# A change to a kernel

A Trainium2 kernel in raw Bass. Each change is traced through the code before it is run; then its result is given, and at the end why.

## The inputs

From the reference program:

~~~python
D_MODEL = 1024
BATCH = 1
SEQ = 1024
DEPTH = 1
MEM_LEN = 256
HEAD_DIM = 64
POOL_WINDOWS = (2, 4, 8, 16)
POOL_GROUPS = len(POOL_WINDOWS)
POOL_WIDTH = D_MODEL // 4
POOL_CH = POOL_WIDTH // POOL_GROUPS
SB_WIDTH = D_MODEL // 2
SB_HEADS = SB_WIDTH // HEAD_DIM
MEM_HEADS = 4
MEM_WIDTH = D_MODEL // 4
MEM_HEAD_DIM = MEM_WIDTH // MEM_HEADS
MIX_WIDTH = POOL_WIDTH + SB_WIDTH + MEM_WIDTH
IN_SPLITS = (POOL_WIDTH, POOL_WIDTH, SB_WIDTH, SB_WIDTH, SB_WIDTH, SB_WIDTH, MEM_WIDTH, MEM_WIDTH)
IN_WIDTH = sum(IN_SPLITS)
Q_BLOCK = 128
EPS = 1e-6
DEPTH_2 = 2
N_A = DEPTH_2 // 2
N_B = DEPTH_2 - N_A
CONV_CH = D_MODEL
CONV_W = 3
N_HEADS = D_MODEL // HEAD_DIM
N_KV_HEADS = 4
GROUP = N_HEADS // N_KV_HEADS
WINDOW = 128
BLOCK = 128
ROT_DIM = HEAD_DIM // 4
ROPE_THETA = 500000.0
NEG_INF = -1e30
_drawn_inputs = setup_inputs
def setup_inputs(seed=0):
    out = dict(first_inputs(seed))
    for name, value in second_inputs(seed + 1).items():
        if name != "x":
            out[name + "_2"] = value
    return out
def setup_inputs(seed=0):
    import zlib
    import numpy as np
    out = dict(_drawn_inputs(seed))
    spreads = {}
    factors = {'norm_g': 3.92,
     'mem_norm_g': 8.0,
     'q_norm_g': 8.0,
     'k_norm_g': 8.0,
     'ln_a_2': 2.787,
     'ln_kv_2': 8.0,
     'k_norm_2': 8.0,
     'ln_b_2': 8.0,
     'q_norm_2': 8.0,
     'sinks_2': 64.0}
    for name, (base, spread) in spreads.items():
        noise = np.random.default_rng([zlib.crc32(name.encode()), seed]).standard_normal(out[name].shape)
        drawn = base * np.exp(spread * noise) if base else spread * noise
        out[name] = __import__('jax').numpy.asarray(drawn.astype(out[name].dtype))
    for name, factor in factors.items():
        out[name] = (out[name] * factor).astype(out[name].dtype)
    return out
~~~

## The kernel

This version passes the check below. Parts that the changes do not touch are left out, as marked.

~~~python
import numpy as np
import concourse.bass as bass
from concourse import mybir
from contextlib import ExitStack
F32 = mybir.dt.float32
F32R = mybir.dt.float32r
U32 = mybir.dt.uint32
ACT = mybir.ActivationFunctionType
ALU = mybir.AluOpType
AX = mybir.AxisListType.X
P = 128
D = 1024
KC = D // P
S = 1024
HALF = 512
# ... lines 16 to 20 left out
B_PAIR = 3
B_LAST = 15
B_MEM = 19
B_GATE = 23
# ... lines 25 to 32 stand in the diff
PAIRS = 4
GROUPS = 8
C_ID, C_BLK, C_PERM, C_ONES, C_LATE, C_WIN, C_ZERO, C_NU, C_NO, C_END = (
    0, 128, 256, 384, 512, 640, 896, 1024, 1152, 1280)
V_G1, V_GM, V_GA, V_GKV, V_GB, V_CONV, V_PS, V_QG, V_KG, V_QG2, V_KG2, V_SINK, V_CNT, V_INV, V_EPS, V_END = (
# ... lines 38 to 40 left out
    half, j = (0, 3 - u) if u < 4 else (1, 11 - u)
# ... lines 42 to 60 left out
def acc_count(half, b, late=False):
    return b + 1 - 4 * (half == 1 and late)
def chunk(t, c, cols=slice(None), rows=slice(None)):
    if isinstance(c, int):
        return t[rows, c, cols]
    return t[rows, bass.ds(c, 1), cols].rearrange("p o n -> p (o n)")
class Chain:
    def __init__(self, eng, sem, i, per):
        self.eng, self.sem, self.i, self.per, self.n = eng, sem, i, per, 0
    def link(self, ins):
        self.n += 1
        ins.then_inc(self.sem, 1)
        self.eng.wait_ge(self.sem, self.i * self.per + self.n)
def build(nc, xT, memT, wall, poolw, consts, vecs, rope, out, x2d, kd):
    ctx = ExitStack()
    with ctx:
        ctx.enter_context(nc.sbuf_tensor("arena", [P, 53120], F32))
        def at(name, kb, shape, dt):
            return nc.alloc_sbuf_tensor_at(name, [P] + shape, dt, offset=BASE + int(kb * KB))
        def sem(name):
            return ctx.enter_context(nc.semaphore(name))
        h0h, h0l = at("h0h", 0, [KC, S], F32R), at("h0l", 32, [KC, S], F32R)
        h1h, h1l = at("h1h", 64, [KC, S], F32R), at("h1l", 96, [KC, S], F32R)
        xs = at("xs", 128, [KC, S], F32)
        wraw = at("wraw", 160, [2, KC, P], F32)
        whi, wlo = at("whi", 168, [2, KC, P], F32R), at("wlo", 176, [2, KC, P], F32R)
        rbc = at("rbc", 184, [S], F32)
        cst = at("cst", 188, [C_NU], F32)
        negu, nego = at("negu", 192, [P], F32R), at("nego", 192.5, [P], F32R)
        vec = at("vec", 193, [V_END], F32)
        M2 = 193.5
        xin = at("xin", 64, [KC, S], F32)
        sq0, ss0 = at("sq0", 128, [2, S], F32), at("ss0", 136, [S], F32)
        ybuf = at("ybuf", 64, [KC, S], F32)
# ... lines 95 to 116 left out
        mph, mpl = at("mph", 136, [2, HALF], F32R), at("mpl", 140, [2, HALF], F32R)
        myt = at("myt", 144, [HALF], F32)
        msm = at("msm", 146, [2, 4, 4], F32)
        pw = at("pw", M2 + 12.5, [2, P], F32)
        pp = [at(f"pp{n}", M2 + 4 + 4.25 * n, [16 + S], F32) for n in (0, 1)]
# ... lines 122 to 142 stand in the diff
        s_ps = ps[:, 2:4, :].rearrange("p a (b c) -> p (a b) c", c=2 * P)
        ident, blkones = cst[:, C_ID:C_ID + P], cst[:, C_BLK:C_BLK + P]
        perm, ones = cst[:, C_PERM:C_PERM + P], cst[:, C_ONES:C_ONES + P]
        late = cst.bitcast(U32)[:, C_LATE:C_LATE + P]
        zero = cst[:, C_ZERO:C_ZERO + P]
        win = cst[:, C_WIN:C_WIN + 2 * P]
        sems = {}
        def sig(name):
            if name not in sems:
                sems[name] = ctx.enter_context(nc.semaphore(name))
            return sems[name]
        const_in, x_in = sig("const_in"), [sig(f"x_in{n}") for n in range(4)]
        w_in = [sig("w_in0"), sig("w_in1")]
        w_hi, w_lo = sig("w_hi"), sig("w_lo")
        acc_ready, acc_free = [sig("acc_ready0"), sig("acc_ready1")], [sig("acc_free0"), sig("acc_free1")]
        h_hi, h_lo = sig("h_hi"), sig("h_lo")
# ... lines 159 to 170 left out
        s_ready, s_free, t_masked, max_ready, m_ready, e_ready, den_ready, p_ready = (
            sig("s_ready"), sig("s_free"), sig("t_masked"), sig("max_ready"), sig("m_ready"), sig("e_ready"),
            sig("den_ready"), sig("p_ready"))
        pt_ready, pt_hi, pt_lo, o_ready, o_low, o_sum, o_done = (
            sig("pt_ready"), sig("pt_hi"), sig("pt_lo"), sig("o_ready"), sig("o_low"), sig("o_sum"), sig("o_done"))
        def group_tokens(g):
            if isinstance(g, int):
                return vtok[:, :, g, :]
            return vtok[:, :, bass.ds(g, 1), :].rearrange("p j o d -> p (j o) d")
        def wait(eng, s, v):
            if not isinstance(v, int) or v > 0:
                eng.wait_ge(s, v)
        def apart(eng):
            eng.sem_inc(sig("apart"), 1)
        def block_done(eng, b, late=False, single=False):
            if single:
                wait(eng, acc_ready[0], b + 1)
            else:
                wait(eng, acc_ready[1], acc_count(1, b, late))
        def block_read(eng, b, late=False, single=False):
            wait(eng, acc_free[0], b + 1)
            if not single:
                wait(eng, acc_free[1], acc_count(1, b, late))
        block = ctx.enter_context(nc.Block())
        @block.sync
        def _(sy):
            sy.dma_start(cst[:, :], consts[:, 0:C_NU]).then_inc(const_in, 16)
            sy.dma_start(af[:, 0, 0:2 * P], consts[:, C_NU:C_END]).then_inc(const_in, 16)
            sy.dma_start(vec[:, :], vecs).then_inc(const_in, 16)
            for n in range(4):
                sy.dma_start(xin[:, 2 * n:2 * n + 2, :], xT[:, 2 * n:2 * n + 2, :]).then_inc(x_in[n], 16)
                if n < 2:
                    sy.dma_start(wraw[:, n, :, :].rearrange("p k m -> p (k m)"), wall[n]).then_inc(w_in[n], 16)
            with sy.Fori(1, NBLK // 2) as i:
                for s in range(2):
                    sy.wait_ge(w_lo, 2 * i + s - 1)
                    sy.dma_start(wraw[:, s, :, :].rearrange("p k m -> p (k m)"),
# ... lines 208 to 218 stand in the diff
                sc.wait_ge(w_in[slot], 16 * (rnd + 1))
                block_done(sc, b - 2, late, single)
                sc.activation(whi[:, slot, :, :], wraw[:, slot, :, :], ACT.Copy).then_inc(w_hi, 1)
            def stack_hi(ip, hd):
                own, oth = slice(64 * hd, 64 * hd + 64), slice(64 - 64 * hd, 128 - 64 * hd)
                block_read(sc, raw_block(ip) + 1)
                wait(sc, z_ready, reused(ip, hd))
                sc.activation(qh[hd][own, :], qraw[own, :], ACT.Copy, scale=0.125)
                sc.activation(qh[hd][oth, :], qraw[own, :], ACT.Copy, scale=0.125)
                sc.activation(kst[hd][own, :], kraw[own, :], ACT.Copy).then_inc(qk_hi, 1)
            def values_hi(ip, hd):
                sc.wait_ge(vt_ready, 2 * ip + hd + 1)
                wait(sc, pv_done, reused(ip, hd))
# ... lines 232 to 261 left out
            def softmax_exp(n, sink, t, sm):
                sc.wait_ge(m_ready, n + 1)
                for q in range(4):
                    ins = sc.activation(t[q], t[q], ACT.Exp, bias=sm[:, 0, q:q + 1], accum_out=sm[:, 1, q:q + 1])
                if sink:
                    ins = sc.activation(sm[:, 2, :], sm[:, 2, :], ACT.Exp)
                ins.then_inc(e_ready, 1)
            def probs_hi(n, dst, src):
                sc.wait_ge(pt_ready, n + 1)
                wait(sc, o_ready, n)
                sc.activation(dst, src, ACT.Copy).then_inc(pt_hi, 1)
            def attended_low(n, dst):
                sc.wait_ge(o_ready, n + 1)
                wait(sc, o_done, n)
                sc.activation(dst, ps[64:128, 6, :], ACT.Copy).then_inc(o_low, 1)
# ... lines 277 to 403 left out
            with sc.Fori(0, KC) as c:
# ... lines 405 to 411 left out
                sc.activation(chunk(h0h, c), cy[:, :], ACT.Copy).then_inc(h_hi, 1)
# ... lines 413 to 419 left out
            norm(5, ps[:, 2:4, :].rearrange("p a b -> p (a b)"), rbc[:, :], S, 1.0 / D, r_log, r_ready, 8)
            for k in range(KC):
                sc.activation(h0h[:, k, :], xs[:, k, :], ACT.Copy, scale=vec[:, V_GB + k:V_GB + k + 1]).then_inc(h_hi, 1)
# ... lines 423 to 505 stand in the diff
                    weight_hi(b + 2, b % 2, b // 2 + 1, late=True)
                block_read(sc, b, True)
                sc.dma_start(out[:, c, :], xs[:, c, :]).then_inc(sig("out_done"), 16)
            sc.wait_ge(sig("out_done"), 16 * KC)
        @block.vector
        def _(ve):
            chain = [0]
            def link(ins):
                chain[0] += 1
                ins.then_inc(sig("dve_chain"), 1)
                ve.wait_ge(sig("dve_chain"), chain[0])
            def read_scaled(dst, b, half, r, late=False, single=False):
                width = M if single else HALF
                ve.wait_ge(acc_ready[half], acc_count(half, b, late))
                ve.tensor_tensor(dst, ps[:, half, 0:width], r, ALU.mult).then_inc(acc_free[half], 1)
            def halves(half):
                return slice(HALF * half, HALF * half + HALF)
            def stack_lo(ip, hd):
                own, oth = slice(64 * hd, 64 * hd + 64), slice(64 - 64 * hd, 128 - 64 * hd)
# ... lines 525 to 533 left out
            def softplus_split(i, n):
# ... lines 535 to 538 left out
                ins = ve.scalar_tensor_tensor(e, ps[:, 2 + n % 4, c0:], 0.0, e, ALU.max, ALU.add)
# ... lines 540 to 594 left out
            for k in range(KC):
# ... lines 596 to 601 left out
                else:
                    ve.wait_ge(sq_used, k)
                    ins = ve.tensor_tensor(ss0[:, :], ss0[:, :], sq0[:, k % 2, :], ALU.add)
# ... lines 605 to 697 left out
            for h in range(4):
                own, oth = slice(64 * (h % 2), 64 * (h % 2) + 64), slice(64 - 64 * (h % 2), 128 - 64 * (h % 2))
                for to in (own, oth):
                    ins = ve.tensor_tensor(mkl[to, h, :], km[own, h // 2, :], mkh.bitcast(F32)[own, h, :],
# ... lines 702 to 708 left out
            for c in range(2):
# ... lines 710 to 715 left out
                for p in range(2):
                    own, oth = slice(64 * p, 64 * p + 64), slice(64 - 64 * p, 128 - 64 * p)
                    ins = ve.tensor_tensor(qs[2 * c + p][oth, :], ybuf[own, 2 + c, :],
# ... lines 719 to 747 left out
                    ve.tensor_tensor(sm[:, 1, :], sm[:, 1, :], sm[:, 2, :], ALU.add).then_inc(sig("den_sum"), 1)
# ... lines 749 to 754 left out
            def probs_lo(n, dst, hi, src):
                ve.wait_ge(pt_hi, n + 1)
                ve.tensor_tensor(dst, src, hi, ALU.subtract).then_inc(pt_lo, 1)
# ... lines 758 to 778 left out
            def y_split_lo(c, base):
                ve.wait_ge(h_hi, base + c + 1)
                ve.tensor_tensor(h0l[:, c, :], ybuf[:, c, :], h0h.bitcast(F32)[:, c, :], ALU.subtract).then_inc(h_lo, 1)
# ... lines 782 to 802 left out
            with ve.Fori(0, KC) as c:
# ... lines 804 to 825 left out
                ve.sem_inc(sig("cy_ready"), 1)
                ve.wait_ge(h_hi, 3 * KC + c + 1)
                cc.link(ve.tensor_tensor(chunk(h0l, c), cy[:, :], chunk(h0h.bitcast(F32), c),
                                         ALU.subtract))
                ve.sem_inc(h_lo, 1)
# ... lines 831 to 835 left out
            for k in range(KC):
                ve.wait_ge(h_hi, 5 * KC + k + 1)
                ve.scalar_tensor_tensor(h0l[:, k, :], xs[:, k, :], vec[:, V_GB + k:V_GB + k + 1],
# ... lines 839 to 934 stand in the diff
                                     ALU.add).then_inc(acc_free[half], 1)
        @block.tensor
        def _(pe):
            def project(b, slot, hi, lo, first, last, late=False, single=False, chunks=None):
                width = M if single else HALF
                for step in range(first, last):
                    half, k = divmod(step, KC)
                    if step == 0:
                        pe.wait_ge(w_lo, b + 1)
                    if k == 0:
                        wait(pe, acc_free[half], acc_count(half, b, late) - 1)
                    if chunks is not None and half == 0:
                        pe.wait_ge(chunks[0], chunks[1] + k + 1)
                    cols = slice(width * half, width * half + width)
                    dst = ps[:, half, 0:width]
# ... lines 950 to 1080 left out
            def group_values(n, values, hi, lo, k0):
                pe.wait_ge(pt_lo, n + 1)
                wait(pe, o_done, n)
                for kb in range(k0, 2):
                    pe.matmul(ps[:, 6, :], values(kb), hi[:, kb, :], start=(kb == k0), stop=False)
                    ins = pe.matmul(ps[:, 6, :], values(kb), lo[:, kb, :], start=False, stop=(kb == 1))
                ins.then_inc(o_ready, 1)
# ... lines 1088 to 1120 left out
            pe.wait_ge(h_lo, 3 * KC)
            with pe.Fori(0, KC) as c:
                for m in range(4):
                    project(B_CONV + 4 * c + m, m % 2, h1h, h1l, 0, 16, late=True)
# ... lines 1125 to 1150 stand in the diff
                    for c in range(2):
                        t = P * (2 * q + j)
# ... lines 1153 to 1186 stand in the diff
            out_blocks(B_OUT3, (h_lo, 6 * KC), True)
_NAMES = ["norm_g", "mem_norm_g", "ln_a_2", "ln_kv_2", "ln_b_2"]
def _constants():
    c = np.zeros((P, C_END), np.float32)
# ... lines 1191 to 1208 left out
def _blocks(w):
    w = np.asarray(w).reshape(KC, P, -1, P)
    return w.transpose(2, 1, 0, 3).reshape(-1, P, D)
def _chunks(v):
    return np.asarray(v).reshape(-1, P).T
def kernel(**inputs):
# ... lines 1215 to 1218 left out
    w_in = _blocks(a["w_in"][0])
    order = [4, 8, 12]
    for i, extra in enumerate((0, 1, 20)):
        order += [5 + i, 9 + i, 13 + i, extra]
# ... lines 1223 to 1232 stand in the diff
        vecs[:, 8 * n:8 * n + 8] = _chunks(a[name])
    vecs[:, V_CONV:V_CONV + 24] = a["conv_a_2"][0, :, 0].reshape(3, KC, P).transpose(2, 1, 0).reshape(P, 24)
    vecs[:, V_PS:V_PS + 2] = _chunks(a["pool_scale"][0])
    for col, name in ((V_QG, "q_norm_g"), (V_KG, "k_norm_g"), (V_QG2, "q_norm_2"), (V_KG2, "k_norm_2")):
        vecs[:, col] = np.concatenate([a[name].reshape(64)] * 2)
# ... lines 1238 to 1256 left out
    x2d = nc.dram_tensor("x2_scratch", (P, KC, S), f32, kind="Internal").ap()
    kd = nc.dram_tensor("key_scratch", (2 * P, S), f32, kind="Internal").ap()
# ... lines 1259 to 1261 left out
~~~

## The check

Each version is built for the chip and then run in the instruction-level simulator with its race detector on. The run must end, and the outputs must be finite and agree with the reference within bounds. A version can fail by a data race, a semaphore race, a deadlock, NaN or inf, wrong values, a read of memory that it has not written, or a refusal by the build. The simulator fills memory that was never written with NaN and refuses most reads of bytes that still belong to an earlier tile.

## Change 1, to the kernel above

~~~diff
--- before.py
+++ after.py
@@ -25,8 +25,10 @@
 B_OUT1 = 28
 B_CONV = 36
 B_OUT2 = 68
-B_KV = 76
-B_Q2 = 80
+B_K2 = 76
+B_Q2 = 78
+B_V2 = 80
+B_NEXT = 82
 B_OUT3 = 96
 NBLK = 104
 UNITS = 24
@@ -122,21 +124,20 @@
         sqx, ssx = at("sqx", M2, [S], F32), at("ssx", M2 + 4, [S], F32)
         cv, cy, ctm = at("cv", M2, [S + 2], F32), at("cy", M2 + 4.25, [S], F32), at("ctm", M2 + 8.25, [S], F32)
         k2 = at("k2", M2, [2, S], F32)
-        v2 = at("v2", 128, [2, S], F32)
+        v2 = at("v2", M2, [2, S], F32)
         rtab = at("rtab", 136, [2, S], F32)
         vtok = at("vtok", 144, [8, 4, 64], F32)
         tq = at("tq", 152, [S], F32)
-        kdup = at("kdup", 156, [S], F32)
+        kdup = at("kdup", 100, [S], F32)
         kdh, kdl = at("kdh", 96, [S], F32R), at("kdl", 100, [S], F32R)
         vs2 = at("vs2", 104, [8, P], F32R)
         q2s = [at(f"q2s{h}", 108 + 4 * h, [S], F32R) for h in range(4)]
         qro = at("qro", 128, [2, S], F32)
-        st = at("st", M2, [4, 2 * P], F32)
+        st = [at("st0", M2, [4, 2 * P], F32), at("st1", 156, [4, 2 * P], F32)]
         p2h = at("p2h", M2 + 4, [2, HALF], F32R)
         p2l = at("p2l", M2 + 8, [2, HALF], F32R)
         y2t = at("y2t", 124, [HALF], F32)
-        y2a = at("y2a", 126, [2, P], F32)
-        sm2 = at("sm2", 127, [4, 4], F32)
+        sm2 = at("sm2", 127, [2, 4, 4], F32)
         nsink_p = at("nsinks", M2 + 14, [16], F32)
         ps = ctx.enter_context(nc.psum_tensor("ps", [P, 8, HALF], F32))
         zb = 2
@@ -208,11 +209,32 @@
                                  wall[bass.ds(2 * i + s, 1)].rearrange("o p n -> (o p) n")).then_inc(w_in[s], 16)
         @block.gpsimd
         def _(pool):
-            with pool.Fori(0, NBLK // 2) as i:
+            def weight_lo(s, b):
+                pool.wait_ge(w_hi, b + 1)
+                pool.tensor_tensor(wlo[:, s, :, :], wraw[:, s, :, :], whi.bitcast(F32)[:, s, :, :],
+                                   ALU.subtract).then_inc(w_lo, 1)
+            def keys_lo(g):
+                pool.wait_ge(sig("q_hi01"), g + 1)
+                for q in range(2):
+                    own, oth = slice(64 * q, 64 * q + 64), slice(64 - 64 * q, 128 - 64 * q)
+                    ins = pool.tensor_tensor(q2s[q][oth, :], qro[own, 0, :], q2s[q].bitcast(F32)[own, :],
+                                             ALU.subtract)
+                ins.then_inc(sig("q_lo01"), 1)
+                pool.wait_ge(sig("k2_hi"), g + 1)
+                pool.tensor_tensor(kdl[:, :], kdup[:, :], kdh.bitcast(F32)[:, :], ALU.subtract)\
+                    .then_inc(sig("k2_lo"), 1)
+            with pool.Fori(0, B_NEXT // 2) as i:
                 for s in range(2):
-                    pool.wait_ge(w_hi, 2 * i + s + 1)
-                    pool.tensor_tensor(wlo[:, s, :, :], wraw[:, s, :, :], whi.bitcast(F32)[:, s, :, :],
-                                       ALU.subtract).then_inc(w_lo, 1)
+                    weight_lo(s, 2 * i + s)
+            weight_lo(0, B_NEXT)
+            keys_lo(0)
+            with pool.Fori(0, 3) as g:
+                for j in (1, 2, 3):
+                    weight_lo(j % 2, B_NEXT + 4 * g + j)
+                keys_lo(g + 1)
+                weight_lo(0, B_NEXT + 4 * g + 4)
+            for b in range(B_NEXT + 13, NBLK):
+                weight_lo(b % 2, b)
         @block.scalar
         def _(sc):
             def weight_hi(b, slot, rnd, late=False, single=False):
@@ -423,83 +445,134 @@
             sc.wait_ge(h_lo, 6 * KC)
             sc.wait_ge(sig("x2_out"), 16 * KC)
             sc.dma_start(rtab[:, :, :], rope).then_inc(sig("rope_in"), 16)
-            for b in range(B_KV, B_KV + 4):
-                weight_hi(b + 2, b % 2, b // 2 + 1, late=True)
-            def head_norm(src, k, zs):
+            def head_square(k, b, src):
+                block_read(sc, b, True)
                 wait(sc, sig("rot_done"), k)
-                wait(sc, sig("z_done"), zs)
                 sc.activation(tq[:, :], src, ACT.Square).then_inc(sig("hn_sq"), 1)
-                for half in range(2):
-                    sc.wait_ge(sig("hn_sum"), 2 * k + half + 1)
-                    cols = slice(HALF * half, HALF * half + HALF)
-                    sc.activation(tq[:, cols], ps[:, 7, :], ACT.Ln, bias=vec[:, V_EPS:V_EPS + 1],
-                                  scale=1.0 / 64).then_inc(sig("hn_log"), 1)
+            def head_log(k, half):
+                sc.wait_ge(sig("hn_sum"), 2 * k + half + 1)
+                cols = slice(HALF * half, HALF * half + HALF)
+                sc.activation(tq[:, cols], ps[:, 7, :], ACT.Ln, bias=vec[:, V_EPS:V_EPS + 1],
+                              scale=1.0 / 64).then_inc(sig("hn_log"), 1)
+            def head_exp(k):
                 sc.wait_ge(sig("hn_log"), 2 * k + 2)
                 sc.activation(tq[:, :], tq[:, :], ACT.Exp, scale=-0.5).then_inc(sig("hn_r"), 1)
-            for c in range(2):
-                block_read(sc, B_KV + c, True)
-                head_norm(k2[:, c, :], c, 0)
-            sc.wait_ge(sig("rot_done"), 2)
-            sc.dma_start(kd.rearrange("(c p) t -> p c t", p=P), k2[:, :, :]).then_inc(sig("k_out"), 16)
+            for k in range(4):
+                b = B_K2 + k
+                weight_hi(b + 2, b % 2, b // 2 + 1, late=True)
+                head_square(k, b, (k2, qro)[k // 2][:, k % 2, :])
+                head_log(k, 0)
+                head_log(k, 1)
+                head_exp(k)
+                if k == 2:
+                    sc.dma_start(kd.rearrange("(c p) t -> p c t", p=P), k2[:, :, :]).then_inc(sig("k_out"), 16)
+            weight_hi(B_V2 + 2, 0, B_V2 // 2 + 1, late=True)
+            def keys_in(g):
+                wait(sc, s_ready, GROUPS * (g + 1))
+                for p in range(2):
+                    sc.dma_start(kdup[64 * p:64 * p + 64, :],
+                                 kd[bass.ds(64 * g, 64), :]).then_inc(sig("k_in"), 16)
+            def queries_hi(g, c):
+                wait(sc, s_ready, GROUPS * (g + 1))
+                sc.wait_ge(sig("rot_done"), 2 * g + c + 3)
+                for p in range(2):
+                    own = slice(64 * p, 64 * p + 64)
+                    ins = sc.activation(q2s[2 * c + p][own, :], qro[own, c, :], ACT.Copy)
+                ins.then_inc(sig(("q_hi01", "q_hi23")[c]), 1)
+            def keys_hi(g):
+                sc.wait_ge(sig("k_in"), 32 * g + 32)
+                sc.activation(kdh[:, :], kdup[:, :], ACT.Copy).then_inc(sig("k2_hi"), 1)
+            def values_hi2(g):
+                wait(sc, o_ready, GROUPS * (g + 1))
+                apart(sc)
+                sc.activation(vs2[:, :, 0:64], group_tokens(g), ACT.Copy).then_inc(sig("vg_hi"), 1)
+            def gates(g):
+                sc.wait_ge(sig("z_raw"), g + 1)
+                sc.activation(qro[:, :, :], qro[:, :, :], ACT.Silu).then_inc(sig("z_act"), 1)
+                sc.preload_act_table_set("natural_log_exp_and_others")
+            def next_weights(g, j):
+                weight_hi(B_NEXT + 4 * g + j, j % 2, B_NEXT // 2 + 2 * g + j // 2, late=True)
+            def sink_exp(G, b):
+                softmax_exp(G, True, [st[b % 2][:, q, (P if b % GROUPS == 0 else 0):] for q in range(4)],
+                            sm2[:, b % 2])
+            def sink_norm(G, b):
+                sc.wait_ge(den_ready, G + 1)
+                for q in range(4):
+                    t = st[b % 2][:, q, (P if b % GROUPS == 0 else 0):]
+                    ins = sc.activation(t, t, ACT.Copy, scale=sm2[:, b % 2, 3, q:q + 1])
+                ins.then_inc(p_ready, 1)
+            def block_hi(G, b):
+                k0 = 1 if b % GROUPS == 0 else 0
+                probs_hi(G, p2h[:, k0:, :], ps[:, 4 + k0:6, :])
+            sc.wait_ge(sig("k_out"), 16)
             for q in range(4):
                 sc.wait_ge(sig("v2_turned"), q + 1)
                 sc.activation(vtok[:, 2 * q:2 * q + 2, :, :].rearrange("p j g d -> p (j g d)"),
                               ps[:, 4 + q % 2, :], ACT.Copy).then_inc(sig("v2_copied"), 1)
-            sc.wait_ge(sig("k_out"), 16)
-            def group_hi(g):
-                sc.wait_ge(sig("kd_used"), g + 1)
-                for p in range(2):
-                    sc.dma_start(kdup[64 * p:64 * p + 64, :],
-                                 kd[bass.ds(64 * g, 64), :]).then_inc(sig("k_in"), 16)
-                wait(sc, s_ready, GROUPS * g + GROUPS)
-                sc.wait_ge(sig("k_in"), 32 * g + 32)
-                sc.activation(kdh[:, :], kdup[:, :], ACT.Copy).then_inc(sig("kg_hi"), 1)
-                for q in range(4):
-                    own = slice(64 * (q % 2), 64 * (q % 2) + 64)
-                    sc.wait_ge(sig("rot_done"), 2 * g + q // 2 + 3)
-                    ins = sc.activation(q2s[q][own, :], qro[own, q // 2, :], ACT.Copy)
-                ins.then_inc(sig("qg_hi"), 1)
-                wait(sc, o_ready, GROUPS * g + GROUPS)
-                apart(sc)
-                sc.activation(vs2[:, :, 0:64], group_tokens(g), ACT.Copy).then_inc(sig("vg_hi"), 1)
-            def q_block(g, b, m):
-                block_read(sc, b, True)
-                head_norm(qro[:, m, :], 2 + 2 * g + m, 2 * g)
-            def z_block(b, k):
-                sc.wait_ge(sig("z_raw"), k + 1)
-                sc.activation(tq[:, :], tq[:, :], ACT.Silu).then_inc(sig("z_act"), 1)
-            def proj_act(g, m):
-                b = B_Q2 + 4 * g + m
-                weight_hi(b + 2, m % 2, B_Q2 // 2 + 2 * g + m // 2 + 1, late=True)
-                if m < 2:
-                    q_block(g, b, m)
-                else:
-                    z_block(b, 2 * g + m - 2)
-                    if m == 3:
-                        sc.preload_act_table_set("natural_log_exp_and_others")
-            for m in range(4):
-                proj_act(0, m)
+                if q == 0:
+                    keys_in(0)
+            queries_hi(0, 0)
+            queries_hi(0, 1)
+            keys_hi(0)
+            values_hi2(0)
+            sink_exp(GROUPS, 0)
+            sink_norm(GROUPS, 0)
+            sink_exp(GROUPS + 1, 1)
+            block_hi(GROUPS, 0)
+            sink_norm(GROUPS + 1, 1)
+            sink_exp(GROUPS + 2, 2)
             def attend(g, last):
-                group_hi(g)
-                for n in range(-2, GROUPS):
+                for n in range(GROUPS):
                     G = GROUPS * (g + 1) + n
-                    if n + 2 < GROUPS:
-                        k0 = P if n + 2 == 0 else 0
-                        softmax_exp(G + 2, True, [st[:, q, k0:] for q in range(4)], sm2)
-                    if 0 <= n + 1 < GROUPS:
-                        k0 = 1 if n + 1 == 0 else 0
-                        probs_hi(G + 1, p2h[:, k0:, :], ps[:, 4 + k0:6, :])
-                    if n >= 0:
-                        attended_low(G, y2t[0:64, :])
-                    if not last and n in (2, 4, 6, 7):
-                        proj_act(g + 1, (2, 4, 6, 7).index(n))
+                    more = lambda lag: n + lag < GROUPS or not last
+                    k = 4 + 2 * g + (n - 2) // 2
+                    if not last and n in (2, 4):
+                        head_square(k, B_NEXT + 4 * g + n // 2 - 1, qro[:, n // 2 - 1, :])
+                    if more(1):
+                        block_hi(G + 1, n + 1)
+                    attended_low(G, y2t[0:64, :])
+                    if not last:
+                        if n in (2, 4):
+                            head_log(k, 0)
+                        if n == 4:
+                            head_log(k, 1)
+                            head_exp(k)
+                    if n == 7 and not last:
+                        values_hi2(g + 1)
+                    if more(2):
+                        sink_norm(G + 2, n + 2)
+                    if n == 2 and not last:
+                        head_log(k, 1)
+                        head_exp(k)
+                    if n == 5 and not last:
+                        queries_hi(g + 1, 1)
+                        keys_hi(g + 1)
+                    if n == 7 and not last:
+                        gates(g)
+                    if more(3):
+                        sink_exp(G + 3, n + 3)
+                    if not last and n % 2 == 0:
+                        next_weights(g, n // 2 + 1)
+                    if n == 4 and not last:
+                        keys_in(g + 1)
+                        queries_hi(g + 1, 0)
+                    if last and n in (0, 3, 6):
+                        b = B_NEXT + 13 + n // 3
+                        weight_hi(b, b % 2, b // 2, late=True)
+                    if last and n == 5:
+                        gates(g)
+                    if last and n >= 6:
+                        block_done(sc, B_OUT3 - 1, True)
+                        for c in range(3 * n - 18, 3 * n - 15):
+                            sc.activation(h0h[:, c, :], ybuf[:, c, :], ACT.Copy).then_inc(h_hi, 1)
             with sc.Fori(0, 3) as g:
                 attend(g, False)
             attend(3, True)
-            sc.wait_ge(sig("gated"), 4 * GROUPS)
+            for c in range(6, KC):
+                sc.wait_ge(sig("gated"), 3 + c - 5)
+                sc.activation(h0h[:, c, :], ybuf[:, c, :], ACT.Copy).then_inc(h_hi, 1)
             for c in range(KC):
-                sc.activation(h0h[:, c, :], ybuf[:, c, :], ACT.Copy).then_inc(h_hi, 1)
-            sc.dma_start(xs[:, :, :], x2d).then_inc(sig("x2_in"), 16)
+                sc.dma_start(xs[:, c, :], x2d[:, c, :]).then_inc(sig(f"x2_in{c}"), 16)
             for c in range(KC):
                 b = B_OUT3 + c
                 if b + 2 < NBLK:
@@ -839,96 +912,157 @@
                                         h0h.bitcast(F32)[:, k, :], ALU.mult, ALU.subtract).then_inc(h_lo, 1)
             ve.wait_ge(r_ready, 3)
             ve.wait_ge(sig("x2_out"), 16 * KC)
-            for half in range(2):
-                read_scaled(k2[:, 0, halves(half)], B_KV, half, rbc[:, halves(half)], True)
-            for m in range(1, 4):
-                for half in range(2):
-                    read_scaled((k2, v2)[m // 2][:, m % 2, halves(half)], B_KV + m, half, rbc[:, halves(half)], True)
-            def rotate(x, k, gain, rc):
+            def head_gain(x, k, gain, rc):
                 ve.wait_ge(sig("hn_r"), k + 1)
                 rc(ve.scalar_tensor_tensor(x, x, gain, tq[:, :], ALU.mult, ALU.mult))
                 ve.sem_inc(sig("hn_norm"), 1)
-                for half in range(2):
-                    ve.wait_ge(sig("turned"), 2 * k + half + 1)
-                    rc(ve.tensor_tensor(tq[:, halves(half)], ps[:, 7, :], rtab[:, 1, halves(half)], ALU.mult))
-                    ve.sem_inc(sig("turn_used"), 1)
+            def rotate_sin(k, half):
+                ve.wait_ge(sig("turned"), 2 * k + half + 1)
+                ve.tensor_tensor(tq[:, halves(half)], ps[:, 7, :], rtab[:, 1, halves(half)], ALU.mult)\
+                    .then_inc(sig("turn_used"), 1)
+            def rotate_sum(x, k, rc):
                 rc(ve.tensor_tensor(x, x, rtab[:, 0, :], ALU.mult))
+                ve.wait_ge(sig("turn_used"), 2 * k + 2)
                 rc(ve.tensor_tensor(x, x, tq[:, :], ALU.add))
                 ve.sem_inc(sig("rot_done"), 1)
-            ve.wait_ge(sig("rope_in"), 16)
-            for c in range(2):
-                rotate(k2[:, c, :], c, vec[:, V_KG2:V_KG2 + 1], link)
-            def group_lo(g, rc):
-                ve.wait_ge(sig("kg_hi"), g + 1)
-                rc(ve.tensor_tensor(kdl[:, :], kdup[:, :], kdh.bitcast(F32)[:, :], ALU.subtract))
-                ve.sem_inc(sig("kd_used"), 1)
-                ve.wait_ge(sig("qg_hi"), g + 1)
-                for q in range(4):
+            link(ve.tensor_scalar(vec[:, V_QG2:V_QG2 + 1], vec[:, V_QG2:V_QG2 + 1], 0.125, None, ALU.mult))
+            for k in range(4):
+                x = (k2, qro)[k // 2]
+                for half in range(2):
+                    read_scaled(x[:, k % 2, halves(half)], B_K2 + k, half, rbc[:, halves(half)], True)
+                ve.wait_ge(acc_free[1], acc_count(1, B_K2 + k, True))
+                gain = (V_KG2, V_QG2)[k // 2]
+                head_gain(x[:, k % 2, :], k, vec[:, gain:gain + 1], link)
+                if k == 0:
+                    ve.wait_ge(sig("rope_in"), 16)
+                rotate_sin(k, 0)
+                rotate_sin(k, 1)
+                rotate_sum(x[:, k % 2, :], k, link)
+            ve.wait_ge(sig("k_out"), 16)
+            for m in range(2):
+                for half in range(2):
+                    read_scaled(v2[:, m, halves(half)], B_V2 + m, half, rbc[:, halves(half)], True)
+            def queries_lo(g):
+                ve.wait_ge(sig("q_hi23"), g + 1)
+                for q in (2, 3):
                     own, oth = slice(64 * (q % 2), 64 * (q % 2) + 64), slice(64 - 64 * (q % 2), 128 - 64 * (q % 2))
-                    ins = ve.tensor_tensor(q2s[q][oth, :], qro[own, q // 2, :], q2s[q].bitcast(F32)[own, :],
+                    ins = ve.tensor_tensor(q2s[q][oth, :], qro[own, 1, :], q2s[q].bitcast(F32)[own, :],
                                            ALU.subtract)
-                ins.then_inc(sig("qk2_stack"), 1)
+                ins.then_inc(sig("q_lo23"), 1)
+            def values_lo2(g):
                 ve.wait_ge(sig("vg_hi"), g + 1)
                 ve.tensor_tensor(vs2[:, :, 64:128], group_tokens(g),
                                  vs2.bitcast(F32)[:, :, 0:64], ALU.subtract).then_inc(sig("v2_stack"), 1)
-            def proj_dve(g, m, rc):
-                b = B_Q2 + 4 * g + m
-                if m < 2:
-                    wait(ve, sig("qk2_stack"), g)
-                    for half in range(2):
-                        read_scaled(qro[:, m, halves(half)], b, half, rbc[:, halves(half)], True)
-                    ve.wait_ge(acc_free[1], acc_count(1, b, True))
-                    rotate(qro[:, m, :], 2 + 2 * g + m, vec[:, V_QG2:V_QG2 + 1], rc)
-                else:
-                    k = 2 * g + m - 2
-                    for half in range(2):
-                        read_scaled(tq[:, halves(half)], b, half, rbc[:, halves(half)], True)
-                    ve.wait_ge(acc_free[1], acc_count(1, b, True))
-                    ve.sem_inc(sig("z_raw"), 1)
-                    ve.wait_ge(sig("z_act"), k + 1)
-                    rc(ve.tensor_copy(chunk(ybuf, 2 * g + m - 2), tq[:, :]))
-                    ve.sem_inc(sig("z_done"), 1)
-            link(ve.tensor_scalar(vec[:, V_QG2:V_QG2 + 1], vec[:, V_QG2:V_QG2 + 1], 0.125, None, ALU.mult))
-            ve.wait_ge(sig("k_out"), 16)
-            ve.sem_inc(sig("kd_used"), 1)
-            for m in range(4):
-                proj_dve(0, m, link)
+            def sink_max(G, b, g):
+                softmax_max(G, st[b % 2][:, :, (P if b % GROUPS == 0 else 0):], sm2[:, b % 2], win,
+                            nsink_p[:, bass.ds(4 * g, 4)], G - 1)
+            def sink_sum(G, b):
+                sm = sm2[:, b % 2]
+                ve.wait_ge(e_ready, G + 1)
+                ve.tensor_tensor(sm[:, 1, :], sm[:, 1, :], sm[:, 2, :], ALU.add).then_inc(sig("den_sum"), 1)
+                ve.wait_ge(sig("den_sum"), G + 1 - GROUPS)
+                ve.reciprocal(sm[:, 3, :], sm[:, 1, :]).then_inc(den_ready, 1)
+            def block_lo(G, b):
+                k0 = 1 if b % GROUPS == 0 else 0
+                probs_lo(G, p2l[:, k0:, :], p2h.bitcast(F32)[:, k0:, :], ps[:, 4 + k0:6, :])
+            def block_out(G, g, n):
+                ve.wait_ge(o_low, G + 1)
+                for p in range(2):
+                    ins = ve.tensor_tensor(
+                        ybuf[64 * p:64 * p + 64, bass.ds(2 * g, 2), P * n:P * n + P],
+                        ps[0:64, 6, :].rearrange("d (c p t) -> d p c t", c=2, p=2)[:, p],
+                        y2t[0:64, :].rearrange("d (c p t) -> d p c t", c=2, p=2)[:, p], ALU.add)
+                ins.then_inc(o_done, 1)
+            def next_query(g, m, half):
+                read_scaled(qro[:, m, halves(half)], B_NEXT + 4 * g + m, half, rbc[:, halves(half)], True)
+            def gate_in(b, m, half):
+                read_scaled(qro[:, m, halves(half)], b, half, rbc[:, halves(half)], True)
+            queries_lo(0)
+            ve.wait_ge(sig("v2_copied"), 4)
+            sink_max(GROUPS, 0, 0)
+            values_lo2(0)
+            sink_sum(GROUPS, 0)
+            sink_max(GROUPS + 1, 1, 0)
+            block_lo(GROUPS, 0)
+            sink_sum(GROUPS + 1, 1)
+            sink_max(GROUPS + 2, 2, 0)
             def attend(g, last, rc):
-                group_lo(g, rc)
-                for n in range(-2, GROUPS):
+                for n in range(GROUPS):
                     G = GROUPS * (g + 1) + n
-                    if n + 2 < GROUPS:
-                        k0 = P if n + 2 == 0 else 0
-                        softmax_max(G + 2, st[:, :, k0:], sm2, win, nsink_p[:, bass.ds(4 * g, 4)], G + 2)
-                    if 0 <= n + 1 < GROUPS:
-                        k0 = 1 if n + 1 == 0 else 0
-                        probs_lo(G + 1, p2l[:, k0:, :], p2h.bitcast(F32)[:, k0:, :], ps[:, 4 + k0:6, :])
-                    if n >= 0:
-                        ve.wait_ge(o_low, G + 1)
-                        for p in range(2):
-                            ins = ve.tensor_tensor(
-                                y2a[64 * p:64 * p + 64, :, :],
-                                ps[0:64, 6, :].rearrange("d (c p t) -> d p c t", c=2, p=2)[:, p],
-                                y2t[0:64, :].rearrange("d (c p t) -> d p c t", c=2, p=2)[:, p], ALU.add)
-                        ins.then_inc(o_done, 1)
+                    more = lambda lag: n + lag < GROUPS or not last
+                    k = 4 + 2 * g + (n - 2) // 2
+                    if more(2):
+                        sink_sum(G + 2, n + 2)
+                    if more(1):
+                        block_lo(G + 1, n + 1)
+                    if n + 3 < GROUPS:
+                        sink_max(G + 3, n + 3, g)
+                    if not last and n == 1:
+                        wait(ve, sig("gated"), g)
+                        next_query(g, 0, 0)
+                    if not last and n == 3:
+                        rotate_sin(k, 0)
+                        rotate_sin(k, 1)
+                    if not last and n == 5:
+                        rotate_sin(k, 1)
+                    if not last and n in (3, 5):
+                        rotate_sum(qro[:, n // 2 - 1, :], k, rc)
+                    block_out(G, g, n)
+                    if last:
+                        if n in (1, 2, 4, 5):
+                            if n == 1:
+                                wait(ve, sig("gated"), g)
+                            gate_in(B_OUT3 - 2 + n // 3, n // 3, (n + 1) % 3 % 2 if n < 3 else n - 4)
+                        if n == 5:
+                            ve.wait_ge(acc_free[1], acc_count(1, B_OUT3 - 1, True))
+                            ve.sem_inc(sig("z_raw"), 1)
+                        if n >= 6:
+                            for c in range(3 * n - 18, 3 * n - 15):
+                                y_split_lo(c, 6 * KC)
+                        continue
+                    if n == 1:
+                        next_query(g, 0, 1)
+                    if n in (2, 4):
+                        ve.wait_ge(acc_free[1], acc_count(1, B_NEXT + 4 * g + n // 2 - 1, True))
+                        head_gain(qro[:, n // 2 - 1, :], k, vec[:, V_QG2:V_QG2 + 1], rc)
+                    if n == 3:
+                        next_query(g, 1, 0)
+                        next_query(g, 1, 1)
+                    if n == 4:
+                        rotate_sin(k, 0)
+                    if n == 5:
+                        ve.wait_ge(sig("q_lo01"), g + 2)
+                        gate_in(B_NEXT + 4 * g + 2, 0, 0)
+                        queries_lo(g + 1)
+                        gate_in(B_NEXT + 4 * g + 2, 0, 1)
+                    if n == 6:
+                        ve.wait_ge(sig("q_lo23"), g + 2)
+                        gate_in(B_NEXT + 4 * g + 3, 1, 0)
+                    if n == 7:
+                        values_lo2(g + 1)
+                        gate_in(B_NEXT + 4 * g + 3, 1, 1)
+                        ve.wait_ge(acc_free[1], acc_count(1, B_NEXT + 4 * g + 3, True))
+                        ve.sem_inc(sig("z_raw"), 1)
+                    if n >= 5:
+                        sink_max(G + 3, n + 3, g + 1)
+                    if n == 7:
                         ve.wait_ge(o_done, G + 1)
-                        dst = ybuf[:, bass.ds(2 * g, 2), P * n:P * n + P]
-                        ve.tensor_tensor(dst, dst, y2a[:, :, :], ALU.mult).then_inc(sig("gated"), 1)
-                        ve.wait_ge(sig("gated"), G + 1 - GROUPS)
-                    if n + 2 < GROUPS:
-                        k0 = P if n + 2 == 0 else 0
-                        softmax_norm(G + 2, st[:, :, k0:], sm2, True)
-                    if not last and n in (2, 4, 6, 7):
-                        proj_dve(g + 1, (2, 4, 6, 7).index(n), rc)
+                        ve.wait_ge(sig("z_act"), g + 1)
+                        y = ybuf[:, bass.ds(2 * g, 2), :]
+                        ve.tensor_tensor(y, y, qro[:, :, :], ALU.mult).then_inc(sig("gated"), 1)
             with ve.Fori(0, 3) as g:
-                gc = Chain(ve, sig("group_chain"), g, 13)
+                gc = Chain(ve, sig("group_chain"), g, 6)
                 attend(g, False, gc.link)
                 assert gc.n == gc.per, gc.n
             attend(3, True, link)
+            ve.wait_ge(o_done, 5 * GROUPS)
+            ve.wait_ge(sig("z_act"), 4)
+            for c in range(2):
+                ve.tensor_tensor(ybuf[:, 6 + c, :], ybuf[:, 6 + c, :], qro[:, c, :], ALU.mult).then_inc(sig("gated"), 1)
+            for c in range(6, KC):
+                y_split_lo(c, 6 * KC)
             for c in range(KC):
-                y_split_lo(c, 6 * KC)
-            ve.wait_ge(sig("x2_in"), 16)
-            for c in range(KC):
+                ve.wait_ge(sig(f"x2_in{c}"), 16)
                 for half in range(2):
                     ve.wait_ge(acc_ready[half], acc_count(half, B_OUT3 + c, True))
                     ve.tensor_tensor(xs[:, c, halves(half)], ps[:, half, :], xs[:, c, halves(half)],
@@ -1125,26 +1259,33 @@
             out_blocks(B_OUT2, (h_lo, 3 * KC), True)
             pe.wait_ge(sq_used, 3 * KC)
             norm_sum(ssx, 2)
-            project(B_KV, 0, h1h, h1l, 0, 16, late=True, chunks=(h_lo, 4 * KC))
-            for m in range(1, 4):
-                project(B_KV + m, m % 2, h1h, h1l, 0, 16, late=True)
-            def head_sums(k):
+            def head_sum(k, half):
                 pe.wait_ge(sig("hn_sq"), k + 1)
-                for half in range(2):
-                    wait(pe, sig("hn_log"), 2 * k + half)
-                    wait(pe, sig("turn_used"), 2 * k)
-                    pe.matmul(ps[:, 7, :], blkones, tq[:, HALF * half:HALF * half + HALF], start=True,
-                              stop=True).then_inc(sig("hn_sum"), 1)
-            def partners(k, x):
+                wait(pe, sig("hn_log"), 2 * k + half)
+                wait(pe, sig("turn_used"), 2 * k)
+                pe.matmul(ps[:, 7, :], blkones, tq[:, HALF * half:HALF * half + HALF], start=True,
+                          stop=True).then_inc(sig("hn_sum"), 1)
+            def partners(k, x, half):
                 pe.wait_ge(sig("hn_norm"), k + 1)
-                for half in range(2):
-                    wait(pe, sig("turn_used"), 2 * k + half)
-                    pe.matmul(ps[:, 7, :], perm, x[:, HALF * half:HALF * half + HALF], start=True,
-                              stop=True).then_inc(sig("turned"), 1)
-            for c in range(2):
-                head_sums(c)
-                partners(c, k2[:, c, :])
-            block_read(pe, B_KV + 3, True)
+                wait(pe, sig("turn_used"), 2 * k + half)
+                pe.matmul(ps[:, 7, :], perm, x[:, HALF * half:HALF * half + HALF], start=True,
+                          stop=True).then_inc(sig("turned"), 1)
+            project(B_K2, 0, h1h, h1l, 0, 16, late=True, chunks=(h_lo, 4 * KC))
+            for k in range(4):
+                b = B_K2 + k + 1
+                hi, lo = ((h1h, h1l), (h0h, h0l), (h0h, h0l), (h1h, h1l))[k]
+                x = (k2, qro)[k // 2][:, k % 2, :]
+                chunks = (h_lo, 5 * KC) if k == 1 else None
+                project(b, b % 2, hi, lo, 0, 6, late=True, chunks=chunks)
+                head_sum(k, 0)
+                project(b, b % 2, hi, lo, 6, 9, late=True, chunks=chunks)
+                head_sum(k, 1)
+                project(b, b % 2, hi, lo, 9, 14, late=True)
+                partners(k, x, 0)
+                project(b, b % 2, hi, lo, 14, 16, late=True)
+                partners(k, x, 1)
+            project(B_V2 + 1, 1, h1h, h1l, 0, 16, late=True)
+            block_read(pe, B_V2 + 1, True)
             for q in range(4):
                 wait(pe, sig("v2_copied"), q - 1)
                 for j in range(2):
@@ -1153,34 +1294,70 @@
                         a = 256 * j + P * c
                         ins = pe.transpose(ps[:, 4 + q % 2, a:a + P], v2[:, c, t:t + P], ident)
                 ins.then_inc(sig("v2_turned"), 1)
-            for m in range(4):
-                project(B_Q2 + m, m % 2, h0h, h0l, 0, 16, late=True, chunks=(h_lo, 5 * KC) if m == 0 else None)
-                if m < 2:
-                    head_sums(2 + m)
-                    partners(2 + m, qro[:, m, :])
-            plan = {0: [(0, 0, 6)], 1: [(0, 6, 12)], 2: [(0, 12, 16), (1, 0, 2)], 3: [(1, 2, 9)],
-                    4: [(1, 9, 16)], 5: [(2, 0, 10)], 6: [(2, 10, 16)], 7: [(3, 0, 16)]}
+            def block_scores(G, b):
+                b = b % GROUPS
+                k0, keys = (P, slice(0, P)) if b == 0 else (0, slice(P * b - P, P * b + P))
+                group_scores(G, lambda q: q2s[q][:, P * b:P * b + P], (kdh[:, keys], kdl[:, keys]), k0)
+            def block_turn(G, b):
+                k0 = 1 if b % GROUPS == 0 else 0
+                group_turn(G, st[b % 2][:, :, P * k0:], k0)
+            def group_split(g):
+                pe.wait_ge(sig("q_lo01"), g + 1)
+                pe.wait_ge(sig("q_lo23"), g + 1)
+                pe.wait_ge(sig("k2_lo"), g + 1)
+            group_split(0)
+            block_scores(GROUPS, 0)
+            block_scores(GROUPS + 1, 1)
+            block_turn(GROUPS, 0)
+            block_scores(GROUPS + 2, 2)
+            ends = (0, 9, 17, 26, 34, 43, 52, 60, 64)
+            last_ends = (0, 6, 11, 16, 22, 27, 32, 32, 32)
+            def beside(g, a, z, last=False):
+                while a < z:
+                    m, e = a // 16, min(z, 16 * (a // 16 + 1))
+                    project((B_OUT3 - 2 if last else B_NEXT + 4 * g) + m, m % 2, h0h, h0l, a % 16, e - 16 * m, late=True)
+                    a = e
             def attend(g, last):
-                pe.wait_ge(sig("qk2_stack"), g + 1)
-                for n in range(-2, GROUPS):
+                for n in range(GROUPS):
                     G = GROUPS * (g + 1) + n
-                    if n + 2 < GROUPS:
-                        b = n + 2
-                        k0, keys = (P, slice(0, P)) if b == 0 else (0, slice(P * b - P, P * b + P))
-                        group_scores(G + 2, lambda q: q2s[q][:, P * b:P * b + P], (kdh[:, keys], kdl[:, keys]), k0)
-                    if 0 <= n + 1 < GROUPS:
-                        k0 = 1 if n + 1 == 0 else 0
-                        group_turn(G + 1, st[:, :, P * k0:], k0)
-                    if n >= 0:
-                        if n == 0:
-                            pe.wait_ge(sig("v2_stack"), g + 1)
-                        group_values(G, lambda kb: vs2[:, n - 1 + kb, :], p2h, p2l, 1 if n == 0 else 0)
-                    if not last and n >= 0:
-                        for m, a, z in plan[n]:
-                            project(B_Q2 + 4 * (g + 1) + m, m % 2, h0h, h0l, a, z, late=True)
-                            if z == 16 and m < 2:
-                                head_sums(2 + 2 * (g + 1) + m)
-                                partners(2 + 2 * (g + 1) + m, qro[:, m, :])
+                    k = 4 + 2 * g + (n - 2) // 2
+                    x = qro[:, max(n // 2 - 1, 0) % 2, :]
+                    if n + 1 < GROUPS or not last:
+                        block_turn(G + 1, n + 1)
+                    if n == 0:
+                        pe.wait_ge(sig("v2_stack"), g + 1)
+                    group_values(G, lambda kb: vs2[:, n - 1 + kb, :], p2h, p2l, 1 if n == 0 else 0)
+                    if n + 3 < GROUPS:
+                        block_scores(G + 3, n + 3)
+                    if last:
+                        beside(g, last_ends[n], last_ends[n + 1], True)
+                        continue
+                    a, z = ends[n], ends[n + 1]
+                    if n == 2:
+                        head_sum(k, 0)
+                        beside(g, a, a + 4)
+                        head_sum(k, 1)
+                        beside(g, a + 4, z)
+                    elif n == 3:
+                        partners(k, x, 0)
+                        beside(g, a, a + 3)
+                        partners(k, x, 1)
+                        beside(g, a + 3, z)
+                    elif n == 4:
+                        head_sum(k, 0)
+                        beside(g, a, a + 2)
+                        head_sum(k, 1)
+                        beside(g, a + 2, z - 2)
+                        partners(k, x, 0)
+                        beside(g, z - 2, z)
+                    else:
+                        if n == 5:
+                            partners(k, x, 1)
+                        beside(g, a, z)
+                    if n == 5:
+                        group_split(g + 1)
+                    if n >= 5:
+                        block_scores(G + 3, n + 3)
             with pe.Fori(0, 3) as g:
                 attend(g, False)
             attend(3, True)
@@ -1223,10 +1400,12 @@
     order += [21, 16, 17, 18]
     rows = np.concatenate([np.arange(0, 256), np.arange(768, 1024), np.arange(256, 768)])
     conv = _blocks(a["w_in_a_2"][0]).reshape(4, KC, P, D)[[1, 2, 0, 3]].transpose(1, 0, 2, 3).reshape(-1, P, D)
-    qz = _blocks(a["w_in_b_2"][0]).reshape(2, 4, 2, P, D).transpose(1, 0, 2, 3, 4).reshape(-1, P, D)
+    qz = _blocks(a["w_in_b_2"][0])
+    kv = _blocks(a["w_kv_2"])
+    beside = [n + m for g in range(3) for n in (2 * g + 2, 8 + 2 * g) for m in range(2)] + [14, 15]
     wall = np.concatenate([w_in[order], _blocks(a["w_mem_kv"][0]), w_in[[19, 2, 3, 22, 23]],
-                           _blocks(a["w_out"][0][rows]), conv, _blocks(a["w_out_a_2"][0]), _blocks(a["w_kv_2"]),
-                           qz, _blocks(a["w_out_b_2"][0])])
+                           _blocks(a["w_out"][0][rows]), conv, _blocks(a["w_out_a_2"][0]), kv[:2], qz[:2],
+                           kv[2:], qz[beside], _blocks(a["w_out_b_2"][0])])
     assert wall.shape == (NBLK, P, D)
     vecs = np.zeros((P, V_END), np.float32)
     for n, name in enumerate(_NAMES):
~~~

### Trace

1. The diff, in order.
- Blocks become K2=76, Q2=78, V2=80, NEXT=82, OUT3=96.
- `v2` moves to M2, `kdup` to 100 KB (onto `kdl`), `st` becomes two tiles (M2 and 156), `sm2` gains a slot, `y2a` goes.
- Pool takes `keys_lo` (`q_lo01`, `k2_lo`) between weight splits.
- Scalar: head norms split, `sink_norm` now on Scalar (`p_ready`), `gates`, staggered weights, early `h0h` copies, per-chunk `x2_in`.
- Vector: same regrouping, `gate_in`, `block_out` into `ybuf`, Chain per 6.
- Tensor: interleaved K/Q/V projections, `ends`, `last_ends`, `beside` (banks 0/1, 7).
- Host: order of `wall`.

2. Memory. Does `kdup` over `kdl`, inside `h1l` (96 to 128 KB), destroy live bytes? `keys_in(0)` follows `v2_turned` 1, and the transposes follow `block_read(pe, B_V2 + 1, True)`, so the `h1l` reads are over. Later, `keys_in(g+1)` waits `s_ready` 8(g+2), which needs `block_scores` of b=7, issued at n=4. The subtraction is elementwise in place after `k2_hi`. `v2` (M2 to M2+8) over `k2` waits `k_out` 16; `st0` over `v2` waits `v2_copied` 4. `st1` at 156 to 160 KB lies in old `xs`, whose copy out is covered by `x2_out`. All closed.

3. Weights. Does Pool split each block once, in order? It does 0..81, then 82; g=0 gives 83, 84, 85, 86; g=2 gives 91, 92, 93, 94; then 95..103. Scalar: 78..81, 82 at round 41, `next_weights` j=1..4 at n=0, 2, 4, 6 (83..86 for g=0), then 95, 96, 97 at n=0, 3, 6 of the last group, then 98..103. Slots and rounds agree. At n=4 block 85 needs 83 done; 83 ends at step 32 and `ends[4]` is 34.

4. Projections of the first four heads. PE runs 77 (h1), 78 and 79 (h0), 80 (h1), matching `kv[:2], qz[:2], kv[2:]`. Block 78 starts only when Vector has read 77 half 0, after `rotate_sum` of k=0; that needs only the partners issued in PE iteration 0. No cycle. Bank 7 passes sum, log, sum, log, partners under `hn_log` and `turn_used`.

5. Softmax pipeline. `sink_max(b)` now passes `G - 1`; the body of `softmax_max` is left out, so its use of that argument stays unread. Order by the printed lines: at n=0 PE turns b=1, computes values 0, scores 3; Scalar norms 2 and exps 3; Vector sums 2, splits 1, maxes 3. Each depends on something issued earlier or in the same trip. `sink_norm` waits `den_ready`, itself behind `e_ready`, so the in-place Copy follows the Exp.

6. Steady group g=0. Accumulator reads on Vector: block 82 half 0 and half 1 at n=1, 83 halves at n=3, 84 halves at n=5, 85 half 0 at n=6, half 1 at n=7. PE step 8 of 83 (combined step 24) falls at n=2 and needs 82 half 1, read at n=1. Step 32 falls at n=3 and needs 83 half 0, read after `block_out(3)`, whose values are already issued. Step 48 at n=5 needs 84 half 0, read once `q_lo01` reaches 2; Pool raises it before its `k2_hi` wait. Chain links: two gains and two sums of two make 6. Every half is read exactly once here.

7. `qro` reuse. `gate_in` of 84 waits `q_lo01` g+2, of 85 `q_lo23` g+2; the next `next_query` waits `gated` g. Readers on Scalar, Pool and PE are covered.

8. Last group, g=3: blocks 94 and 95. Does `gate_in` still read each half once? The line is `gate_in(B_OUT3 - 2 + n // 3, n // 3, (n + 1) % 3 % 2 if n < 3 else n - 4)` for n in (1, 2, 4, 5).
- n=1: block 94, m=0, half 2 % 3 % 2 = 0.
- n=2: block 94, m=0, half 3 % 3 % 2 = 0.
- n=4: block 95, m=1, half 0.
- n=5: block 95, m=1, half 1.
Half 0 of block 94 is read twice and half 1 never.

9. Effect on the counts. `acc_count(1, b, True)` is b-3. After block 93 `acc_free[1]` holds 90. Only `read_scaled` and the final residual adds raise it on Vector at this point. In `project`, `wait(pe, acc_free[half], acc_count(half, b, late) - 1)` at k == 0: block 94 half 1 (step 8) needs 90, met. Block 95 half 1 (step 24) needs 92 - 1 = 91. `last_ends` gives n=4 the steps 22 to 26, so PE meets that wait in trip n=4, after values 4 and scores 7.

10. Can Vector reach another increment of `acc_free[1]`? At n=4 `gate_in` on 95 half 0 passes: steps 16..23 are done. At n=5 Vector's `block_lo(G + 1, 6)` needs the turn of b=6, which PE issues in its n=5 trip, behind the stuck wait. Even past that, `gate_in` of 95 half 1 needs `acc_ready[1]` 92, which only those stuck steps give. Scalar's `block_hi(G + 1, 6)` waits on the same turn. The three engines stop.

11. Could the doubled half-0 read race first? PE rewrites bank 0 for block 95 at step 16, in trip n=3. Its `group_values` there waits `o_done` for `block_out(2)`, which Vector issues after the second `gate_in`. The extra `acc_free[0]` count would harm only block 96 and later ones, which are never reached. No earlier race follows.

12. Weighing: the missing half-1 read of block 94 is fixed by Python arithmetic at build time and holds on every schedule. The left-out `softmax_max` body is only an open point. The forecast is that PE waits forever for `acc_free[1]` to reach 91 in the last group, with Vector and Scalar waiting behind it.

Verdict before the run: it deadlocks (chance of passing: 3 in 100).

### Result

The version failed with a data race.

~~~text
RaceCondition: Single-core race (core 0)
READ(vtok_120) without proper synchronization with prior op WRITE(vtok_120) which is Activation instruction #737, but this READ is only synchronized with Activation instructions through #736.
Prior Instruction I-1626 : ACT Activation wait:S[v2_turned]>=3 out=[dt.float32@vtok_120_set+1024:[[2048, 128], [1, 512]]] in=[dt.float32@ps_set+2048:[[4096, 128], [1, 512]], 0, 1, 0] func=ActivationFunctionType.Copy  update:S[v2_copied]++1
Current Instruction I-1641 : ACT Activation out=[dt.float32r@vs2_125_set:[[1024, 128], [128, 8], [1, 64]]] in=[dt.float32@vtok_120_set:[[2048, 128], [256, 8], [1, 64]], 0, 1, 0] func=ActivationFunctionType.Copy  update:S[vg_hi]++1
~~~

## Trying a fix

The message names two Scalar instructions. I-1626, Activation #737, is the q = 2 copy into `vtok`: it waits for `v2_turned` 3 and raises `v2_copied`. I-1641 is `values_hi2(0)`, which reads all eight token blocks. At g = 0 its only wait is `o_ready`, likely already met by earlier work, and nothing before it on Scalar waits for the last copies. PE's q = 3 turn waits for `v2_copied` 2, so Scalar knows its copies only through #736. The change's new prologue calls `values_hi2(0)` without that order. A repair can supply `v2_copied` 4 on Scalar; Vector already has it, and later groups inherit it. Separately, step 8's `gate_in` slip is real and would stop PE later, so its half must become 0, 1, 0, 1.

~~~diff
--- before.py
+++ after.py
@@ -515,4 +515,5 @@
             queries_hi(0, 1)
             keys_hi(0)
+            sc.wait_ge(sig("v2_copied"), 4)
             values_hi2(0)
             sink_exp(GROUPS, 0)
@@ -1013,5 +1014,5 @@
                             if n == 1:
                                 wait(ve, sig("gated"), g)
-                            gate_in(B_OUT3 - 2 + n // 3, n // 3, (n + 1) % 3 % 2 if n < 3 else n - 4)
+                            gate_in(B_OUT3 - 2 + n // 3, n // 3, (n - 1) % 3)
                         if n == 5:
                             ve.wait_ge(acc_free[1], acc_count(1, B_OUT3 - 1, True))
~~~

All four increments of `v2_copied` come from copies already issued, so the new wait must end and orders the `vtok` read behind them. With halves 0, 1, 0, 1 at n = 1, 2, 4, 5, `acc_free[1]` reaches 91 before PE's step 24 and 92 before `z_raw`. Neither edit alters a link count or space. The remaining risk is a further fault in the later groups, above all in the left-out `softmax_max` with its new argument `G - 1`. Chance of passing: 74 in 100.

The patched version failed with a data race.

~~~text
RaceCondition: Serialization hazard (Pool instruction with Q7 core 4 writing SBUF partitions 64-79 then Pool instruction with Q7 core 0 writing SBUF partitions 64-79): the earlier instruction is Pool instruction #128 and engine Pool is only synchronized with Pool instructions through #127 when the current instruction issues; two Q7 cores both reading, or both writing, the same 16 SBUF partitions at the same time can corrupt data and hang the Pool engine (seen on trn2 hardware). Make the Pool engine wait for the earlier instruction's completion before it issues the current one.
Earlier instruction:
I-195 :  PL TensorTensor wait:S[w_hi]>=83 out=[dt.float32r@wlo_56_set:[[2048, 128], [1, 1024]]] in=[dt.float32@wraw_54_set:[[2048, 128], [1, 1024]], dt.float32@whi_55_set:[[2048, 128], [1, 1024]]] op=AluOpType.subtract  update:S[w_lo]++1
Current instruction:
[cut]
~~~

### A second try, on top of the first

The `vtok` race is gone; another fault that it hid now shows. The printed half names I-195, Pool #128: the split of block 82, whose core 4 writes partitions 64-79 of `wlo`. The current half is cut, but the next Pool code, `keys_lo(0)`, fits: at q = 0 its output starts at partition 64, so core 0 writes 64-79. Its only wait, `q_hi01`, gives nothing about #128. Later groups repeat this after block 85 + 4g. The same slip follows inside `keys_lo`: the `kdl` subtraction uses core 4 where q = 0 and 1 used core 0, behind `k2_hi` only. The q = 0 and 1 pair keeps each core on its own two sets. Pool must wait for `w_lo` 83, then `B_NEXT + 4 * g + 4` in the loop, and for `q_lo01` before `kdl`.

~~~diff
--- before.py
+++ after.py
@@ -221,4 +221,5 @@
                                              ALU.subtract)
                 ins.then_inc(sig("q_lo01"), 1)
+                pool.wait_ge(sig("q_lo01"), g + 1)
                 pool.wait_ge(sig("k2_hi"), g + 1)
                 pool.tensor_tensor(kdl[:, :], kdup[:, :], kdh.bitcast(F32)[:, :], ALU.subtract)\
@@ -228,8 +229,10 @@
                     weight_lo(s, 2 * i + s)
             weight_lo(0, B_NEXT)
+            pool.wait_ge(w_lo, B_NEXT + 1)
             keys_lo(0)
             with pool.Fori(0, 3) as g:
                 for j in (1, 2, 3):
                     weight_lo(j % 2, B_NEXT + 4 * g + j)
+                pool.wait_ge(w_lo, B_NEXT + 4 * g + 4)
                 keys_lo(g + 1)
                 weight_lo(0, B_NEXT + 4 * g + 4)
~~~

Each new wait counts increments of Pool instructions already issued, so none can deadlock. Before `keys_lo(g + 1)` blocks 0 to 85 + 4g are split, which is 86 + 4g increments and equals `B_NEXT + 4 * g + 4`. The weight split after `kdl` uses the same whole-width core layout, so it needs nothing. No printed Pool pair with differing cores stays open. The left-out `softmax_max` and the unrun later groups remain the risk. Chance of passing: 77 in 100.

The patched version passed the check.

The run confirms the last patch as a whole: the check passes (not run on a chip). It cures the faults. Its three Pool waits were not tested one by one, and the `gate_in` deadlock was never reached, so it rests on the count. Given up is Pool overlap before `keys_lo` and before `kdl`, and some Scalar overlap before `values_hi2(0)`. The `q_lo01` wait could also stand after the `k2_hi` wait.

## Why change 1 failed

The deciding rule for `vtok` comes from the first message: queue order alone does not order a same-engine read after a write. In the earlier kernel the query `head_norm` calls came after the copies, and their `hn_log` waits covered later Activations. The change moved the two initial query ones ahead of the copies, so that all four initial `head_exp` calls stand there. The Trainium skill measures stale same-engine reads, mainly on VectorE, but one intervening VectorE op removed them. Here five Activations lie between the q=3 copy and the read, so harm on a chip is unclear.

The second fault has its own rule. Pool's Q7 cores are counted from the operand's start partition, and the Trainium skill says that consecutive Pool instructions are no barrier between cores. Before the change Pool ran only full-width splits, so each core kept its own partitions. This hazard is real on trn2.

The trace in hindsight. No step visited `vtok` on Scalar. Step 2 used `v2_copied` 4 only to protect `st0`, and step 5 began at trip n=0, past the prologue. Step 3 counted Pool's weight splits but did not ask which Q7 core serves which partitions in `keys_lo`, whose operands start at 0 and at 64.

The half-0 count in steps 8 to 10 holds: half 1 of block 94 is never read, and 91 is unreachable. That fault was not run, since the race came first. The patched version lacks it: `(n - 1) % 3` gives 0, 1, 0, 1.

Step 11 is false. Vector issues `block_out(G, g, n)` before `gate_in` in the same trip, so `o_done` from `block_out(2)` does not cover the second half-0 read. PE's step 16 write to bank 0 waits `acc_free[0]` 95, already met by the first read. The printed lines therefore leave a possible race there too (not run).

To carry over. When a reordering changes which waits stand between an engine's buffer fills and its own reads of them, list for each such read the semaphore wait that covers the last fill. A partner's wait that lags the fills, such as `q - 1`, covers only the earlier ones.
